# A change to a kernel

A Trainium2 kernel in raw Bass. Each change is traced through the code before it is run; then its result is given, and at the end why.

## The inputs

From the reference program:

~~~python
D_MODEL = 1024
BATCH = 1
SEQ = 256
DEPTH = 2
GRID_W = 64
CTX_LEN = 256
N_MIXERS = 4
Q_BLOCK = 128
ROPE_BASE = 10000.0
EPS = 1e-6
ADA_CHUNKS = 6
RET_HEADS = 4
RET_DK = D_MODEL // RET_HEADS
RET_DV = 2 * RET_DK
RET_CHUNK = 128
DIFF_HEADS = 8
DIFF_DH = D_MODEL // (2 * DIFF_HEADS)
DIFF_DV = 2 * DIFF_DH
NA_HEADS = 16
NA_DH = D_MODEL // NA_HEADS
NA_WIN_H = 8
NA_WIN_W = 16
MLA_HEADS = 16
MLA_Q_RANK = 256
MLA_KV_RANK = 128
MLA_NOPE = 64
MLA_ROPE = 32
MLA_V = 64
MLA_QK = MLA_NOPE + MLA_ROPE
FFN_HIDDEN = -(-8 * D_MODEL // (3 * 256)) * 256
N_MIXERS_2 = 2
D_FF = 4 * D_MODEL
CONV_WIDTH = 31
CONV_DIM = D_MODEL
MLSTM_INNER = 2 * D_MODEL
MLSTM_HEADS = 4
MLSTM_HEAD_DIM = MLSTM_INNER // MLSTM_HEADS
QKV_CONV_WIDTH = 5
CHUNK = 128
N_A = (DEPTH + 1) // 2
N_B = DEPTH // 2
ALPHA = (2 * DEPTH) ** 0.25
BETA = (8 * DEPTH) ** -0.25
LN_EPS = 1e-5
_drawn_inputs = setup_inputs
def setup_inputs(seed=0):
    out = dict(first_inputs(seed))
    for name, value in second_inputs(seed + 1).items():
        if name != "x":
            out[name + "_2"] = value
    return out
def setup_inputs(seed=0):
    import zlib
    import numpy as np
    out = dict(_drawn_inputs(seed))
    spreads = {}
    factors = {'ret_norm_g': 8.0,
     'diff_q_norm_g': 8.0,
     'diff_k_norm_g': 8.0,
     'diff_lambda': 8.0,
     'diff_subln_g': 24.052,
     'ada_b_2': 2.995,
     'conv_b_pw1_2': 8.0,
     'conv_b_dw_2': 8.0,
     'conv_ln_g_2': 35.719,
     'conv_ln_b_2': 41.824,
     'conv_b_pw2_2': 22.635,
     'ml_b_conv_2': 8.0,
     'ml_b_o_2': 26.115,
     'ml_gn_g_2': 28.546,
     'ml_skip_2': 28.586}
    for name, (base, spread) in spreads.items():
        noise = np.random.default_rng([zlib.crc32(name.encode()), seed]).standard_normal(out[name].shape)
        drawn = base * np.exp(spread * noise) if base else spread * noise
        out[name] = __import__('jax').numpy.asarray(drawn.astype(out[name].dtype))
    for name, factor in factors.items():
        out[name] = (out[name] * factor).astype(out[name].dtype)
    return out
~~~

## The kernel

This version passes the check below. Parts that the changes do not touch are left out, as marked.

~~~python
import math
from contextlib import ExitStack
import numpy as np
import concourse.bass as bass
from concourse import mybir
P = 128
D = 1024
LAT = 256
CTX = 256
TOK = LAT + CTX
DC = D // P
GRID_W = 64
RET_HEADS, RET_DK, RET_DV = 4, 256, 512
DIFF_HEADS, DIFF_DH, DIFF_DV = 8, 64, 128
FFN = 2816
FFN_C = FFN // P
MLP_HALF_C = 16
# ... lines 18 to 26 left out
ML_INNER, ML_HEADS, ML_DH, ML_TAPS = 2048, 4, 512, 5
MLC = ML_INNER // P
# ... lines 29 to 32 left out
ALPHA = 4 ** 0.25
EPS, LN_EPS = 1e-6, 1e-5
ADA_TILES = 48
PHASES = [("ret_qk", 16), ("ret_v", 16), ("ret_g", 16), ("ret_out", 16), ("ffn0_in", 44), ("ffn0_out", 22),
# ... lines 37 to 41 left out
FIRST = {}
_n = 0
for _name, _count in PHASES:
    FIRST[_name] = _n
    _n += _count
N_TILES = _n
COUNT = dict(PHASES)
MLP_PARTS = ((("mlp0a_in", "mlp0a_out", 0), ("mlp0b_in", "mlp0b_out", MLP_HALF_C)),
# ... lines 50 to 56 stand in the diff
for _t in range(MLC):
    UP += ([("g", 26 + _t)] if _t < 6 else []) + [("z", _t)]
# ... lines 59 to 65 left out
SLOTS = 4
LOOKAHEAD = SLOTS - 1
# ... lines 68 to 79 left out
SHARED = {"conv_w_hi_done": ("decay_exp", RET_HEADS),
# ... lines 81 to 97 left out
          "c4_raw": ("d_exp", 32),
          "c4_hi": ("d_score", 32),
          "lat_sum": ("ada_first4", 32),
# ... lines 101 to 115 stand in the diff
          "cin_lo_done": ("att_done", 3 * RET_HEADS),
# ... lines 117 to 136 left out
def program(nc, weights, ada, c_rows_d, x_t, ctx2_t, vecs_d, consts_d, ret_rope_d, ret_decay_d, diff_tab_d, lam_d,
# ... lines 138 to 143 left out
    MUL, ADD, SUB, MAX, MIN = ALU.mult, ALU.add, ALU.subtract, ALU.max, ALU.min
    ctx = ExitStack()
    with ctx:
        base = (nc.sbuf_base + 31) // 32 * 32
        def at(name, shape, offset, dt=F32):
            return nc.alloc_sbuf_tensor_at(name, shape, dt, offset=base + offset)
        K = 1024
        RAW = at("w_raw", [P, SLOTS, 1024], 0)
        WHI = at("w_hi", [P, SLOTS, 1024], 16 * K, F32R)
        WLO = at("w_lo", [P, SLOTS, 1024], 32 * K, F32R)
        X = at("x_res", [P, DC, TOK], 48 * K)
        H_AT, ARENA, TMP_AT, CONST_AT = 64 * K, 96 * K, 192 * K, 202 * K
        HHI = at("h_hi", [P, DC, TOK], H_AT, F32R)
        HLO = at("h_lo", [P, DC, TOK], H_AT + 16 * K, F32R)
        TMP = at("tmp", [P, 2560], TMP_AT)
        IDENT = at("ident", [P, P], CONST_AT)
        ONES = at("ones", [P, P], CONST_AT + 512)
        MOD = at("mod", [P, 4 * 2 * ADA_TILES], CONST_AT + 1024)
        VECS = at("vecs", [P, N_VEC], CONST_AT + 1024 + 1536)
        FUSE_AT = CONST_AT + 1024 + 1536 + 4 * ((N_VEC + 7) // 8 * 8)
        FUSE = at("fuse", [P, 6 * DC], FUSE_AT)
        CELL = at("cell", [P, 2], FUSE_AT + 6 * DC * 4)
# ... lines 166 to 185 left out
        RSTAT = at("ret_stat", [P, 32], H_AT + 30 * K)
# ... lines 187 to 210 left out
        DCOL = at("diff_col", [P, 256], ARENA + 88 * K)
# ... lines 212 to 222 left out
        def conv_rows(T, p, first, n=GRID_W):
            return T[:, p % CONV_RING, :].rearrange("p (r w) -> p r w", w=CONV_PITCH)[:, :, first:first + n]
        MHI = at("mlp_hi", [P, MLP_HALF_C, TOK], ARENA, F32R)
# ... lines 226 to 237 stand in the diff
        MV = at("ml_v", [P, 4, 2048], H_AT)
        BO = at("ml_b_o", [P, 4096], ARENA + 64 * K)
        MOG = at("ml_o_grp", [P, 2, 2, 1024], ARENA + 80 * K)
        XCL = at("ml_xc_lat", [P, MLC, LAT], ARENA + 64 * K)
# ... lines 242 to 245 left out
        MH = at("ml_h", [P, 2, 2048], ARENA + 32 * K)
# ... lines 247 to 257 left out
        MYHI = at("ml_y_hi", [P, MLC, LAT], ARENA, F32R)
        MYLO = at("ml_y_lo", [P, MLC, LAT], ARENA + 16 * K, F32R)
# ... lines 260 to 275 left out
        PS = [ctx.enter_context(nc.psum_tensor(f"bank{i}", [P, 512], F32)) for i in range(8)]
        sems = {}
        def S(name):
            held = SHARED[name][0] if name in SHARED else name
            if held not in sems:
                sems[held] = ctx.enter_context(nc.semaphore(held))
            return sems[held]
        def N(name, n):
            return (SHARED[name][1] if name in SHARED else 0) + n
        raw_full = [S(f"raw_full{s}") for s in range(SLOTS)]
        ada_full = [S(f"ada_full{s}") for s in range(2)]
        def vec(name, c=0, n=1):
            return VECS[:, VEC[name] + c:VEC[name] + c + n]
        def mod(layer, chunk, c, stream):
            a = layer * 2 * ADA_TILES + (chunk * DC + c) * 2 + stream
            return MOD[:, a:a + 1]
        STREAMS = ((0, slice(0, LAT)), (1, slice(LAT, TOK)))
# ... lines 293 to 312 left out
        def bank_ready(eng, ph, o, group=0):
# ... lines 314 to 317 left out
                eng.wait_ge(S("tile_done"), FIRST[ph] + COUNT[ph] // groups * (group + 1))
# ... lines 319 to 325 left out
        DO_TURNS = ((4, (0,)), (5, (1,)), (6, (2, 3)), (7, (4, 5)), (4, (6, 7)))
        block = ctx.enter_context(nc.Block())
# ... lines 328 to 396 left out
            sp.wait_ge(S("tile_done"), FIRST["ffn0_out"])
# ... lines 398 to 421 left out
        def _(pool):
# ... lines 423 to 438 left out
            pool.wait_ge(S("tile_done"), FIRST["ret_g"] + COUNT["ret_g"])
            pool.dma_start(RET_MASK[:, :, :], ret_decay_d[:, 2:4, :]).then_inc(S("mask_in"), 16)
            pool.wait_ge(S("tile_done"), FIRST["ffn0_out"] + COUNT["ffn0_out"])
# ... lines 442 to 452 left out
            pool.wait_ge(S("tile_done"), FIRST["ffn1_out"] + COUNT["ffn1_out"])
# ... lines 454 to 480 left out
            pool.wait_ge(S("tile_done"), FIRST["ml_q"] + COUNT["ml_q"])
# ... lines 482 to 494 left out
            pool.dma_start(XCL[:, :, :], xc_spill).then_inc(S("xcl_back"), 16)
            pool.wait_ge(S("ml_scores_done"), ML_HEADS)
            pool.dma_start(MZ2[:, :, :], z_spill).then_inc(S("z_back"), 16)
            for c in range(MLC):
                pool.wait_ge(S("ml_y_hi"), c + 1)
                pool.tensor_tensor(MYLO[:, c, :], tmp(c % 4, LAT), MYHI[:, c, :].bitcast(F32), SUB)\
# ... lines 501 to 506 stand in the diff
            mm = nc.tensor.matmul
            def split_mm(out, lhs, rhs, start, stop):
                mm(out, lhs[0], rhs[0], start=start, stop=False)
                mm(out, lhs[0], rhs[1], start=False, stop=False)
                return mm(out, lhs[1], rhs[0], start=False, stop=stop)
            def w(slot, a, n):
                return WHI[:, slot, a:a + n], WLO[:, slot, a:a + n]
            def half_rows(g0, banks, m, j, between):
                for s in range(LOOKAHEAD):
                    pe.wait_ge(S("w_lo_done"), g0 + s + 1)
# ... lines 517 to 528 left out
                            last.then_inc(S("tile_done"), 1)
            def half_cols(ph, hi, lo, ready, ready_base, bank_left, j, tail, steps):
                g0, n = FIRST[ph], COUNT[ph]
                for k in range(n - tail):
                    slot = (g0 + k) % SLOTS
# ... lines 534 to 542 left out
                    last.then_inc(S("tile_done"), 1)
# ... lines 544 to 560 left out
                        last.then_inc(S("tile_done"), tail)
# ... lines 562 to 581 left out
            def ln_steps(i, j, xbase):
# ... lines 583 to 589 left out
                if i == DC - 1:
                    for n in range(DC - 3, DC):
                        lat_square_sum(n, 1, j)
                    for c in range(DC):
                        pe.wait_ge(S("x_upd"), xbase + c + 1)
                        last = mm(PS[3][:, L_COLS], ONES[:, :], X[:, c, C_COLS], start=c == 0, stop=c == DC - 1)
                    last.then_inc(S("ln_sum_done"), 1)
            def ln_between(k, q):
# ... lines 598 to 604 stand in the diff
                def tile(t, i, s):
                    slot, bank = (g0 + s) % SLOTS, s % 8
                    pe.wait_ge(S("w_lo_done"), t + (g0 + 1))
# ... lines 608 to 615 stand in the diff
                    last.then_inc(S("tile_done"), 1)
                for s in range(LOOKAHEAD):
                    if half is None:
                        pe.wait_ge(S("w_lo_done"), g0 + s + 1)
                    pe.wait_ge(S(free[s % kinds]), granted + s // kinds + 1)
                if upd0 is not None:
                    pe.wait_ge(S("x_upd"), upd0 + LOOKAHEAD)
# ... lines 623 to 630 left out
                            last.then_inc(S("tile_done"), 1)
# ... lines 632 to 640 left out
            def gemm_cols(ph, T, hi, lo, ready, ready_base, bank_left=None):
# ... lines 642 to 653 left out
                    last.then_inc(S("tile_done"), 1)
# ... lines 655 to 668 left out
                    last.then_inc(S("tile_done"), 1)
            def square_sums(q, T, bank):
                for c in range(DC):
                    pe.wait_ge(S("sq_done"), q * DC + c + 1)
                    mm(PS[bank][:, 0:T], ONES[:, :], tmp(3 + c % 2, T), start=c == 0, stop=c == DC - 1)\
                        .then_inc(S("sq_used"), 1)
            def feature_sums(z, T, ready, ready_base, bank):
                for c in range(DC):
                    pe.wait_ge(S(ready), ready_base + c + 1)
                    last = mm(PS[bank][:, 0:T], ONES[:, :], z[:, c, 0:T], start=c == 0, stop=c == DC - 1)
                last.then_inc(S("ln_sum_done"), 1)
# ... lines 680 to 774 left out
                    last.then_inc(S("tile_done"), 1)
# ... lines 776 to 862 left out
                    last.then_inc(S("tile_done"), 1)
# ... lines 864 to 895 left out
                last.then_inc(S("tile_done"), 1)
# ... lines 897 to 921 left out
                        last.then_inc(S("tile_done"), 1)
# ... lines 923 to 933 left out
                conv_feature_sum(c)
# ... lines 935 to 953 stand in the diff
                        pe.wait_ge(S("w_lo_done"), g0 + n_half * half + s + 1)
                        if half == 0:
                            pe.wait_ge(S("mlp_free"), free0 + 2 * s + 2)
# ... lines 957 to 996 stand in the diff
                        out_tokens(done + COUNT[ph_in] - 8, before + 8)
                    elif n:
                        half_cols(ph_out, mhi, mlo, "mlp_free", before + 8, relu_left, 3, 2,
                                  lambda i: ln_steps(i, 3, xbase + 16))
                    else:
                        gemm_cols(ph_out, T, mhi, mlo, "mlp_free", before + 8, relu_left)
# ... lines 1003 to 1016 left out
            for n in range(LOOKAHEAD, COUNT["up"]):
                kind, t = UP[n]
                slot = (g0 + n) % SLOTS
                pe.wait_ge(S("w_lo_done"), g0 + n + 1)
                if kind == "g":
                    jc, ih = t // 2, t % 2
                    for half in range(2):
                        bank = PS[4 + 2 * ih + half]
# ... lines 1025 to 1037 left out
                last.then_inc(S("tile_done"), 1)
# ... lines 1039 to 1094 left out
                    last.then_inc(S("tile_done"), 1)
# ... lines 1096 to 1118 left out
                    last.then_inc(S("tile_done"), 1)
# ... lines 1120 to 1157 left out
            for h in range(ML_HEADS):
# ... lines 1159 to 1168 left out
                for n, (d, t, keys) in enumerate(parts):
# ... lines 1170 to 1172 left out
                    for i, j in enumerate(keys):
                        last = mm(PS[6 + n % 2][:, :], MPT(h, d)[:, j, t * P:(t + 1) * P],
                                  MV2[:, j, 512 * h:512 * (h + 1)], start=i == 0, stop=i == len(keys) - 1)
# ... lines 1176 to 1191 stand in the diff
            def f(out, in_, func, **kw):
                return nc.scalar.activation(out, in_, func, **kw)
            own = Chain(act, S("act_own"))
            def hi(n, slot, first=False):
                act.wait_ge(raw_full[slot], raw_full_value(n, slot))
                if not first:
                    act.wait_ge(S("tile_done"), n - LOOKAHEAD)
                f(WHI[:, slot, :], RAW[:, slot, :], ACT.Copy).then_inc(S("w_hi_done"), 1)
            def hi_ahead(ph, t, s):
                n0 = FIRST[ph] + LOOKAHEAD
                hi(t + n0, (n0 + s) % SLOTS, first=isinstance(t, int) and t + n0 < SLOTS)
            def weights_only(ph, less=0):
                tiles(act, COUNT[ph] - less, SLOTS, lambda t, i, s: hi_ahead(ph, t, s))
# ... lines 1205 to 1209 left out
            def squares(q, T, z, ready, ready_base, bank=0):
                for c in range(DC):
                    act.wait_ge(S(ready), ready_base + c + 1)
                    if c >= 2:
                        act.wait_ge(S("sq_used"), q * DC + c - 1)
                    f(tmp(3 + c % 2, T), z[:, c, 0:T], ACT.Square).then_inc(S("sq_done"), 1)
                f(CELL[:, 1:2], ONES[:, 0:1], ACT.Sqrt)
                std(q, T, bank, 1 if bank else 0)
            def h_hi(m, T, shift):
                for c in range(DC):
                    act.wait_ge(S("raw_done"), m * DC + c + 1)
                    for st, cols in STREAMS[:T // LAT]:
                        last = f(HHI[:, c, cols], hbuf(c)[:, cols], ACT.Identity, bias=shift(c, st))
                    last.then_inc(S("h_hi_done"), 1)
# ... lines 1224 to 1283 left out
            def fused_shift(c, st):
                return FUSE[:, 2 * DC + 2 * c + st:2 * DC + 2 * c + st + 1]
# ... lines 1286 to 1323 left out
                act.wait_ge(S("tile_done"), t + (FIRST["ret_g"] + 1))
# ... lines 1325 to 1371 left out
                        act.wait_ge(S("tile_done"), t + (FIRST[ph] + 1))
# ... lines 1373 to 1393 left out
                act.wait_ge(S("tile_done"), FIRST["diff_qk"] + t + 1)
# ... lines 1395 to 1465 left out
                    act.wait_ge(S("tile_done"), FIRST["pw1"] + t + 1)
# ... lines 1467 to 1478 left out
            for c in range(DC):
# ... lines 1480 to 1483 left out
                f(HHI[:, c, :], tmp(c % 2), ACT.Copy).then_inc(S("cz_hi_done"), 1)
            weights_only("pw2", 1)
# ... lines 1486 to 1497 stand in the diff
                    def tile(t, i, s):
                        hi_ahead(ph, t, s)
                        act.wait_ge(S("tile_done"), t + (FIRST[ph] + 1))
                        act.wait_ge(S("mlp_free"), t + (before + 7))
                        f(tmp(3 + s % 2, T), PS[s][:, 0:T], ACT.Relu).then_inc(S("m_relu_done"), 1)
                        act.wait_ge(S("m_relu_done"), t + (done + 1))
# ... lines 1504 to 1528 left out
                    act.wait_ge(S("tile_done"), FIRST["up"] + n + 1)
                    f(XMHI[:, t, :], PS[t % 4][:, :], ACT.Copy).then_inc(S("up_hi_done"), 1)
                elif kind == "z":
                    act.wait_ge(S("tile_done"), FIRST["up"] + n + 1)
# ... lines 1533 to 1565 left out
            act.wait_ge(S("tile_done"), FIRST["ml_k"])
# ... lines 1567 to 1604 left out
            last.then_inc(S("exp_m_done"), 1)
# ... lines 1606 to 1621 stand in the diff
            V = nc.vector
            own = Chain(dve, S("dve_own"))
            def lo(n, slot):
                dve.wait_ge(S("w_hi_done"), n + 1)
                V.tensor_tensor(WLO[:, slot, :], RAW[:, slot, :], WHI[:, slot, :].bitcast(F32), SUB)\
                    .then_inc(S("w_lo_done"), 1)
# ... lines 1628 to 1650 left out
            def weights_only(ph, n_ada=0, g0=0, area=None, less=0):
                def both(t, i, s):
                    lo_ahead(ph, t, s)
                    ada_tile(t, i, s, SLOTS, g0, area)
                tiles(dve, n_ada, SLOTS, both)
                tiles(dve, COUNT[ph] - less - n_ada, SLOTS, lambda t, i, s: lo_ahead(ph, t + n_ada, s + n_ada))
# ... lines 1657 to 1690 left out
            def residual(ph, T, layer, gate, x0):
                for o in range(DC):
                    bank_ready(dve, ph, o)
                    for st, cols in streams(T):
                        last = V.scalar_tensor_tensor(X[:, o, cols], PS[o][:, cols], mod(layer, gate, o, st),
                                                      X[:, o, cols], MUL, ADD)
                    last.then_inc(S("x_upd"), 1)
                dve.wait_ge(S("x_upd"), x0 + DC)
# ... lines 1699 to 1703 left out
                        dve.wait_ge(S("tile_done"), FIRST[ph] + COUNT[ph] - tail)
# ... lines 1705 to 1719 left out
                    dve.wait_ge(S("tile_done"), FIRST[ph] + COUNT[ph])
# ... lines 1721 to 1797 left out
                    V.tensor_tensor(X[:, c, C_COLS], X[:, c, C_COLS], tmp(2)[:, C_COLS], SUB).then_inc(S("z_centered"), 1)
# ... lines 1799 to 1810 left out
                    V.tensor_tensor(z[:, c, 0:T], z[:, c, 0:T], tmp(2, T), SUB).then_inc(S("z_centered"), 1)
# ... lines 1812 to 1814 left out
                V.scalar_tensor_tensor(a, x, -1.0, x, MUL, MAX).then_inc(S("ls_abs"), 1)
# ... lines 1816 to 1860 left out
                dve.wait_ge(S("tile_done"), FIRST["ret_qk"] + t + 1)
# ... lines 1862 to 1960 left out
                        dve.wait_ge(S("tile_done"), t + (FIRST[ph] + t0 + 1))
# ... lines 1962 to 2151 left out
                dve.wait_ge(S("tile_done"), FIRST["pw1"] + t + 1)
# ... lines 2153 to 2183 left out
            def norm_gains(g, b, j, layer, first):
                a = layer * 2 * ADA_TILES
                sc, sh = (MOD[:, a + 2 * DC * k:a + 2 * DC * (k + 1)] for k in (first + 1, first))
                gain, bias = vec(g, 8 * j, DC), vec(b, 8 * j, DC)
                f_gain, f_bias = FUSE[:, 0:2 * DC], FUSE[:, 2 * DC:4 * DC]
                a_gain, a_bias = FUSE[:, 4 * DC:5 * DC], FUSE[:, 5 * DC:6 * DC]
                for st in range(2):
                    V.tensor_tensor(f_gain[:, st::2], sc[:, st::2], gain, MUL)
                    V.tensor_tensor(f_bias[:, st::2], sc[:, st::2], bias, MUL)
                V.tensor_scalar(a_gain, gain, ALPHA, None, MUL)
                own(V.tensor_scalar(a_bias, bias, ALPHA, None, MUL))
                own(V.tensor_tensor(f_bias, f_bias, sh, ADD))
            for c in range(DC):
                for st, cols in STREAMS:
                    g = mod(2, 2, c, st)
                    own(V.tensor_tensor(FUSE[:, 0:1], vec("b_pw2", c), g, MUL))
                    last = V.tensor_scalar(X[:, c, cols], X[:, c, cols], ALPHA, FUSE[:, 0:1], MUL, ADD)
# ... lines 2201 to 2229 stand in the diff
                        tok_centered(t, half)
# ... lines 2231 to 2236 stand in the diff
                    return f_gain[:, 2 * c + st:2 * c + st + 1]
                def bias_of(c, st):
                    return f_bias[:, 2 * c + st:2 * c + st + 1]
                if half is not None:
                    ph, n, gate = half
                    ln_halves(ph, q, m, n, ln, 2, gate, gain_of, bias_of)
                    return
                layer_norm(ln, q, T, X)
                modulate(m, T, gain_of, bias_of)
            def keep_x(c, T):
                own(V.tensor_tensor(X[:, c, 0:T], X[:, c, 0:T], tmp(2, T), MUL))
                a_gain, a_bias = FUSE[:, 4 * DC:5 * DC], FUSE[:, 5 * DC:6 * DC]
                own(V.tensor_scalar(X[:, c, 0:T], X[:, c, 0:T], a_gain[:, c:c + 1], a_bias[:, c:c + 1], MUL, ADD))
            def weights_and_keep(ph, T, n_ada=0, g0=0, area=None):
                for t in range(COUNT[ph]):
# ... lines 2252 to 2254 left out
                    if 4 <= t < 4 + DC:
                        keep_x(t - 4, T)
# ... lines 2257 to 2264 stand in the diff
                        lo_ahead(ph, t, s)
# ... lines 2266 to 2268 left out
                        dve.wait_ge(S("m_relu_done"), t + (done + 1))
# ... lines 2270 to 2278 left out
                    elif j == 0:
# ... lines 2280 to 2285 left out
                        norm_gains("ln2_g", "ln2_b", 0, 3, 0)
# ... lines 2287 to 2307 stand in the diff
                    norm_modulate(ln + 1, q + 1, 6, T, (ph_out, 3, 5))
# ... lines 2309 to 2327 left out
            dve.wait_ge(S("tile_done"), FIRST["up"] + COUNT["up"])
# ... lines 2329 to 2512 left out
            for h in range(ML_HEADS):
                z, r = MH[:, 1, 512 * h:512 * (h + 1)], ML_HEADS + h
# ... lines 2515 to 2536 stand in the diff
    pos = np.arange(LAT)
# ... lines 2538 to 2540 left out
def _constants():
# ... lines 2542 to 2558 left out
    block = (p[:, None] // DIFF_DH == p[None, :] // DIFF_DH).astype(f32)
# ... lines 2560 to 2574 left out
    return np.stack([a, b], axis=1).reshape(-1, P, 1024)
def _cols(w):
    k, n = w.shape
    return w.reshape(k // P, P, n // 1024, 1024).transpose(2, 0, 1, 3).reshape(-1, P, 1024)
def _col_halves(w):
    return w.reshape(-1, 2, P, 2, 512).transpose(3, 0, 2, 1, 4).reshape(-1, P, 1024)
# ... lines 2581 to 2583 left out
    return np.stack([kinds[kind][t] for kind, t in UP])
def _chunks(v):
    return v.reshape(-1, P).T
def kernel(**inputs):
# ... lines 2588 to 2594 left out
    def mlp(j):
        w1 = _rows(a["mlp_w1_2"][j])
        if j:
            return [w1, _col_halves(a["mlp_w2_2"][j])]
        w2 = _cols(a["mlp_w2_2"][j])
        return [w1[:16], w2[:16], w1[16:], w2[16:]]
    ret, diff, pw1 = a["ret_w_in"][0], a["diff_w_in"][0], a["conv_w_pw1_2"][0]
    up = a["ml_w_up_2"][0]
    diff_rows = _rows(diff[:, :2048])
    parts = [_rows(ret[:, :2048]), _cols(ret[:, 2048:4096]), _rows(ret[:, 4096:]), _cols(a["ret_w_out"][0]),
# ... lines 2605 to 2611 stand in the diff
                                                                 a["ada_w_2"][0], a["ada_w_2"][1])])
# ... lines 2613 to 2653 left out
    assert vecs.shape == (P, N_VEC)
# ... lines 2655 to 2661 stand in the diff
              "w_gate": w_gate, "sel": sel, "ln_rows": ln_rows}
# ... lines 2663 to 2671 left out
~~~

## The check

Each version is built for the chip and then run in the instruction-level simulator with its race detector on. The run must end, and the outputs must be finite and agree with the reference within bounds. A version can fail by a data race, a semaphore race, a deadlock, NaN or inf, wrong values, a read of memory that it has not written, or a refusal by the build. The simulator fills memory that was never written with NaN and refuses most reads of bytes that still belong to an earlier tile.

## Change 1, to the kernel above

~~~diff
--- before.py
+++ after.py
@@ -50,7 +50,7 @@
              (("mlp1_in", "mlp1_out", 2 * MLP_HALF_C),))
 BANK_PHASES = [("ret_v", 2, 8), ("ret_out", 1, 8), ("ffn0_out", 1, 8), ("diff_v", 1, 8), ("diff_out", 1, 8),
                ("ffn1_out", 1, 8), ("pw2", 1, 8), ("mlp0a_out", 1, 8), ("mlp0b_out", 1, 8), ("ml_v", 2, 8),
-               ("ml_o", 4, 4), ("ml_k", 2, 8), ("ml_q", 2, 8), ("down", 1, 8)]
+               ("ml_o", 4, 4), ("ml_k", 2, 8), ("ml_q", 2, 8)]
 UP = [("x", 0), ("x", 1), ("x", 2)]
 for _t in range(3, MLC):
     UP += [("g", 2 * (_t - 3)), ("g", 2 * (_t - 3) + 1), ("x", _t)]
@@ -101,15 +101,23 @@
           "lat_centered": ("ada_first5", 32),
           "x_part": ("ada_first6", 32),
           "ctx_bank": ("ada_first7", 32),
-          "g2_diag": ("d_max", 32),
-          "g2_rows": ("d_p", 16),
-          "g2_copied": ("d_pt", 16),
+          "g_diag": ("d_max", 32),
+          "g_rows": ("d_p", 16),
+          "g_copied": ("d_pt", 16),
           "x_turned": ("d_tr", 16),
-          "y_tok": ("d_pv", 16),
-          "tok_var": ("do_hi_done", 5),
-          "tok_std": ("ls_abs", 2),
+          "zn_turned": ("d_tr", 17),
+          "down_tok": ("d_pv", 16),
+          "y_tok": ("d_pv", 19),
+          "down_var": ("do_hi_done", 5),
+          "tok_var": ("do_hi_done", 7),
+          "down_std": ("ls_abs", 2),
+          "tok_std": ("ls_abs", 4),
           "tok_out": ("ls_u", 2),
-          "x_kept": ("ls_ln", 2),
+          "down_nmr": ("ls_ln", 2),
+          "zn_act": ("ls_exp", 2),
+          "zn_dve": ("d_exp", 40),
+          "f0_hi": ("d_p", 20),
+          "f1_hi": ("d_score", 40),
           "ln_rows_in": ("tri_in", 16),
           "conv_w_lo_done": ("decay_used", RET_HEADS),
           "cin_hi_done": ("on_done", 4 * RET_HEADS),
@@ -226,12 +234,20 @@
         MLO = at("mlp_lo", [P, MLP_HALF_C, TOK], ARENA + 32 * K, F32R)
         MHI1 = at("mlp1_hi", [P, 2 * MLP_HALF_C, LAT], ARENA, F32R)
         MLO1 = at("mlp1_lo", [P, 2 * MLP_HALF_C, LAT], ARENA + 32 * K, F32R)
-        LNROWS = at("ln_rows", [P, 2, 1024], ARENA + 64 * K)
-        G2ROW = at("g2_row", [P, 2, 512], ARENA + 72 * K)
-        ZTOK = at("z_tok", [P, 2, 2, 512], ARENA + 76 * K)
-        G2DIAG = at("g2_diag", [P, DC, P], ARENA + 84 * K)
-        ZSTAT = at("z_stat", [P, 2, 12], ARENA + 88 * K)
-        ZCOL = at("z_col", [P, 2, 4], ARENA + 89 * K)
+        ZD = at("z_down", [P, 2, 2, 512], ARENA + 64 * K)
+        LNROWS = at("ln_rows", [P, 4, 1024], ARENA + 72 * K)
+        ZTOK = at("z_tok", [P, 2, 2, 512], ARENA + 88 * K)
+        GDIAG = at("g_diag", [P, 2 * DC, P], H_AT + 16 * K)
+        SPARE = at("h_spare", [P, DC, TOK], H_AT)
+        ZCOLS = at("z_cols", [P, 64], H_AT + 31 * K)
+        ZSTAT = ZCOLS[:, 0:24].rearrange("p (t n) -> p t n", t=2)
+        ZCOL = ZCOLS[:, 32:40].rearrange("p (t n) -> p t n", t=2)
+        def gate_row(g, half):
+            a = (4, 0)[g] + 2 * half
+            return SPARE[:, a:a + 2, LAT:TOK]
+        def halves(T):
+            return T.rearrange("p (a n) -> p a n", a=2)
+        FRAW = [TMP[:, 1024 * t:1024 * (t + 1)].rearrange("p (c n) -> p c n", c=DC) for t in range(2)]
         XMHI = at("xm_hi", [P, MLC, TOK], ARENA, F32R)
         XMLO = at("xm_lo", [P, MLC, TOK], ARENA + 32 * K, F32R)
         MZ = at("ml_z", [P, MLC, LAT], ARENA + 64 * K)
@@ -501,6 +517,12 @@
                     .then_inc(S("ml_y_lo"), 1)
             pool.wait_ge(S("ml_y_raw"), MLC)
             pool.dma_start(LNROWS[:, :, :], ln_rows_d).then_inc(S("ln_rows_in"), 16)
+            for t in range(1, LOOKAHEAD):
+                n = FIRST["mlp1_in"] + t
+                pool.wait_ge(S("w_lo_done"), n)
+                pool.wait_ge(S("w_hi_done"), n + 1)
+                pool.tensor_tensor(WLO[:, n % SLOTS, :], RAW[:, n % SLOTS, :], WHI[:, n % SLOTS, :].bitcast(F32), SUB)\
+                    .then_inc(S("w_lo_done"), 1)
             relu_lo(1, LAT)
         @block.tensor
         def _(pe):
@@ -598,7 +620,7 @@
                 if 1 <= k < 5:
                     for i in (2 * k - 2, 2 * k - 1):
                         ctx_square_sum(q, i)
-            def gemm_rows(ph, T, m, free, body=8, granted=0, upd0=None, half=None, bank_left=None):
+            def gemm_rows(ph, T, m, free, body=8, granted=0, upd0=None, half=None):
                 g0, kinds = FIRST[ph], len(free)
                 for name in free:
                     pe.sem_inc(S(name), 8 // kinds)
@@ -608,8 +630,6 @@
                     pe.wait_ge(S(free[s % kinds]), i * (body // kinds) + (granted + s // kinds + 1))
                     if upd0 is not None and isinstance(t, int) and t < 8:
                         pe.wait_ge(S("x_upd"), upd0 + t + 1)
-                    if bank_left is not None and isinstance(t, int) and t < 8:
-                        bank_left(t)
                     for k in range(DC):
                         last = split_mm(PS[bank][:, 0:T], w(slot, k * P, P), (HHI[:, k, 0:T], HLO[:, k, 0:T]),
                                         k == 0, k == DC - 1)
@@ -935,19 +955,19 @@
             square_sums(4, TOK, 7)
             pe.wait_ge(S("std_done"), 5)
             half_cols("pw2", HHI, HLO, "cz_lo_done", 0, None, 2, 2, lambda i: ln_steps(i, 2, 32))
-            def g2_rows_left(t):
-                if t >= 6:
-                    pe.wait_ge(S("g2_copied"), N("g2_copied", t - 5))
+            def tok_block(ph, hi, lo, half, s, t, stop):
+                n_half = COUNT[ph] // 2
+                slot = (FIRST[ph] + n_half * half + s) % SLOTS
+                tok = slice(t * P, (t + 1) * P)
+                for kk in range(2):
+                    k = 2 * s + kk
+                    last = split_mm(PS[2 * t + half][:, :], (hi[:, k, tok], lo[:, k, tok]),
+                                    w(slot, 512 * kk, 512), k == 0, stop and kk == 1)
+                return last
             def out_tokens(relu0, free0):
                 g0, n_half = FIRST["mlp1_out"], MLP_HALF_C
-                def block(half, s, t, start, stop):
-                    slot = (g0 + n_half * half + s) % SLOTS
-                    tok = slice(t * P, (t + 1) * P)
-                    for kk in range(2):
-                        k = 2 * s + kk
-                        last = split_mm(PS[2 * t + half][:, :], (MHI1[:, k, tok], MLO1[:, k, tok]),
-                                        w(slot, 512 * kk, 512), start and kk == 0, stop and kk == 1)
-                    return last
+                def block(half, s, t):
+                    return tok_block("mlp1_out", MHI1, MLO1, half, s, t, s == n_half - 1)
                 for half in range(2):
                     tail = 0 if half == 0 else LOOKAHEAD
                     for s in range(n_half - tail):
@@ -957,40 +977,32 @@
                         for t in range(2):
                             if s == 0:
                                 pe.wait_ge(S("m_relu_done"), relu0 + 2 * t + half + 1)
-                            last = block(half, s, t, s == 0, s == n_half - 1)
-                            if s == n_half - 1 and t == 0:
-                                last.then_inc(S("y_tok"), 1)
+                            last = block(half, s, t)
                         last.then_inc(S("tile_done"), 1)
-                    if half == 0:
-                        pe.wait_ge(S("x_kept"), N("x_kept", 1))
-                        pe.wait_ge(S("m_relu_done"), relu0 + 8)
-                        for t in range(2):
-                            for c in range(DC):
-                                last = nc.tensor.transpose(PS[4 + 2 * t + c // 4][:, c % 4 * P:(c % 4 + 1) * P],
-                                                           X[:, c, t * P:(t + 1) * P], IDENT[:, :])
-                        last.then_inc(S("x_turned"), 1)
                 for s in range(n_half - LOOKAHEAD, n_half):
                     pe.wait_ge(S("w_lo_done"), g0 + n_half + s + 1)
-                    last = block(1, s, 0, False, s == n_half - 1)
+                    last = block(1, s, 0)
                 last.then_inc(S("y_tok"), 1)
                 for s in range(n_half - LOOKAHEAD, n_half):
-                    last = block(1, s, 1, False, s == n_half - 1)
+                    last = block(1, s, 1)
                 last.then_inc(S("y_tok"), 1)
+            def turn_normed():
+                for t in range(2):
+                    pe.wait_ge(S("zn_dve"), N("zn_dve", t + 1))
+                    pe.wait_ge(S("zn_act"), N("zn_act", t + 1))
+                    for c in range(DC):
+                        last = nc.tensor.transpose(PS[4 + 2 * t + c // 4][:, c % 4 * P:(c % 4 + 1) * P],
+                                                   ZD[:, t, c // 4, c % 4 * P:(c % 4 + 1) * P], IDENT[:, :])
+                        if c % 2:
+                            last.then_inc(S("zn_turned"), 1)
             def mlp(j, T, q, m, xbase):
                 if j:
-                    feature_sums(X, T, "x_upd", xbase, 0)
-                    square_sums(q, T, 1)
-                    pe.wait_ge(S("g2_diag"), N("g2_diag", 1))
-                    for half in range(2):
-                        mm(PS[6 + half][:, :], ONES[:, :], G2DIAG[:, 4 * half:4 * half + 4, :]
-                           .rearrange("p c n -> p (c n)"), start=True, stop=True).then_inc(S("g2_rows"), 1)
-                    pe.wait_ge(S("std_done"), q + 1)
+                    turn_normed()
                 mhi, mlo = (MHI, MLO) if j == 0 else (MHI1, MLO1)
                 for n, (ph_in, ph_out, done) in enumerate(MLP_PARTS[j]):
                     before = done + 8 * (2 * j + n)
                     gemm_rows(ph_in, T, m, ["mlp_free"], granted=before, upd0=xbase + 8 if n else None,
-                              half=None if j or n else (2, lambda k: ln_between(k, q)),
-                              bank_left=g2_rows_left if j else None)
+                              half=None if j or n else (2, lambda k: ln_between(k, q)))
                     def relu_left(o, n=done + COUNT[ph_in] - 8):
                         pe.wait_ge(S("m_relu_done"), n + o + 1)
                     if j:
@@ -1176,16 +1188,51 @@
                     last.then_inc(S("ml_num"), 1)
                 if h + 2 < ML_HEADS:
                     ml_scores(h + 2)
-            pe.wait_ge(S("hn_done"), 8)
-            for f in range(MLC):
+            pe.wait_ge(S("g_diag"), N("g_diag", 1))
+            for n, bank in enumerate((0, 2, 1, 3)):
+                mm(PS[bank][:, :], ONES[:, :], GDIAG[:, 4 * n:4 * n + 4, :].rearrange("p c n -> p (c n)"),
+                   start=True, stop=True).then_inc(S("g_rows"), 1)
+            def turn_h(f):
                 if f >= 4:
                     pe.wait_ge(S("ml_y_done"), f - 3)
                 for t in range(2):
-                    last = nc.tensor.transpose(PS[f % 4][:, t * P:(t + 1) * P], MH[:, t, f * P:(f + 1) * P],
+                    last = nc.tensor.transpose(PS[4 + f % 4][:, t * P:(t + 1) * P], MH[:, t, f * P:(f + 1) * P],
                                                IDENT[:, :])
                 last.then_inc(S("hn_tr"), 1)
-            pe.wait_ge(S("ml_y_done"), 16)
-            gemm_cols("down", LAT, MYHI, MYLO, "ml_y_lo", 0)
+            g0, n_half = FIRST["down"], MLC // 2
+            def down_block(half, s, t):
+                return tok_block("down", MYHI, MYLO, half, s, t, s == n_half - 1)
+            pe.wait_ge(S("hn_done"), 8)
+            for f in range(4):
+                turn_h(f)
+            for s in range(n_half):
+                for f in range(4 + 2 * s, min(6 + 2 * s, MLC)):
+                    turn_h(f)
+                pe.wait_ge(S("w_lo_done"), g0 + s + 1)
+                pe.wait_ge(S("ml_y_lo"), 2 * s + 2)
+                for t in range(2):
+                    if s == 0:
+                        pe.wait_ge(S("g_copied"), N("g_copied", t + 1))
+                    last = down_block(0, s, t)
+                last.then_inc(S("tile_done"), 1)
+            pe.wait_ge(S("ml_y_done"), MLC)
+            for t in range(2):
+                for c in range(DC):
+                    last = nc.tensor.transpose(PS[4 + 2 * t + c // 4][:, c % 4 * P:(c % 4 + 1) * P],
+                                               X[:, c, t * P:(t + 1) * P], IDENT[:, :])
+            last.then_inc(S("x_turned"), 1)
+            pe.wait_ge(S("g_copied"), N("g_copied", 4))
+            for s in range(n_half - LOOKAHEAD):
+                pe.wait_ge(S("w_lo_done"), g0 + n_half + s + 1)
+                for t in range(2):
+                    last = down_block(1, s, t)
+                last.then_inc(S("tile_done"), 1)
+            for s in range(n_half - LOOKAHEAD, n_half):
+                pe.wait_ge(S("w_lo_done"), g0 + n_half + s + 1)
+                last = down_block(1, s, 0)
+            last.then_inc(S("down_tok"), 1)
+            for s in range(n_half - LOOKAHEAD, n_half):
+                down_block(1, s, 1).then_inc(S("tile_done"), 1)
             mlp(1, LAT, 7, 7, 32 + 8 + 16)
         @block.scalar
         def _(act):
@@ -1486,12 +1533,6 @@
             def mlp(j, T, q, m, ln):
                 if j == 0:
                     ln_halves("pw2", q, m, 2, ln, fused_shift)
-                else:
-                    squares(q, T, X, "z_centered", ln * DC, 1)
-                    h_hi(m, T, fused_shift)
-                    for half in range(2):
-                        act.wait_ge(S("g2_rows"), N("g2_rows", half + 1))
-                        f(G2ROW[:, half, :], PS[6 + half][:, :], ACT.Copy).then_inc(S("g2_copied"), 1)
                 mhi = MHI if j == 0 else MHI1
                 for n, (ph, ph_out, done) in enumerate(MLP_PARTS[j]):
                     before = done + 8 * (2 * j + n)
@@ -1606,16 +1647,67 @@
             for h in range(1, ML_HEADS):
                 for d in range(2):
                     ml_exps(h, d)
+            act.wait_ge(S("ml_scores_done"), ML_HEADS)
+            for g in range(2):
+                for c in range(DC):
+                    last = f(GDIAG[:, DC * g + c, :], IDENT[:, :], ACT.Copy, scale=mod(3, (2, 5)[g], c, 0))
+            last.then_inc(S("g_diag"), 1)
+            f(CELL[:, 1:2], ONES[:, 0:1], ACT.Sqrt)
             act.wait_ge(S("ret_var"), 17)
             f(GN_VAR, GN_VAR, ACT.Sqrt).then_inc(S("ret_std"), 1)
             act.wait_ge(S("ret_nmr"), 17)
             for h in range(ML_HEADS):
                 z = MH[:, 0, 512 * h:512 * (h + 1)]
                 f(z, z, ACT.Identity, scale=GN_RSTD[:, h:h + 1], bias=GN_NMR[:, h:h + 1]).then_inc(S("hn_done"), 1)
-            for c in range(MLC):
+            def copy_gate_row(n):
+                act.wait_ge(S("g_rows"), N("g_rows", n + 1))
+                f(gate_row(n // 2, n % 2), halves(PS[(0, 2, 1, 3)[n]][:, :]), ACT.Copy).then_inc(S("g_copied"), 1)
+            def y_hi(c):
                 act.wait_ge(S("ml_y_raw"), c + 1)
                 f(MYHI[:, c, :], tmp(c % 4, LAT), ACT.Copy).then_inc(S("ml_y_hi"), 1)
-            weights_only("down")
+            for n in range(2):
+                copy_gate_row(n)
+            for c in range(6):
+                y_hi(c)
+            for n in range(2, 4):
+                copy_gate_row(n)
+            for t in range(COUNT["down"] - 2):
+                hi_ahead("down", t, t)
+                if t < 5:
+                    y_hi(6 + 2 * t)
+                    y_hi(7 + 2 * t)
+            def down_root(t):
+                act.wait_ge(S("down_var"), N("down_var", t + 1))
+                f(ZCOL[:, t, 2:3], ZCOL[:, t, 1:2], ACT.Sqrt, bias=vec("eps", 1)).then_inc(S("down_std"), 1)
+            def down_normed(t):
+                act.wait_ge(S("down_nmr"), N("down_nmr", t + 1))
+                f(ZD[:, t, 1, :], ZD[:, t, 1, :], ACT.Identity, scale=ZCOL[:, t, 3:4], bias=ZCOL[:, t, 0:1])\
+                    .then_inc(S("zn_act"), 1)
+            def fused_gain(c):
+                return FUSE[:, 2 * c:2 * c + 1]
+            def turned(t, c):
+                return PS[4 + 2 * t + c // 4][:, c % 4 * P:(c % 4 + 1) * P]
+            def first_features(g):
+                act.wait_ge(S("zn_turned"), N("zn_turned", g + 1))
+                for c in (2 * g, 2 * g + 1):
+                    f(FRAW[0][:, c, :], turned(0, c), ACT.Identity, scale=fused_gain(c), bias=fused_shift(c, 0))
+                    last = f(HHI[:, c, 0:P], turned(0, c), ACT.Identity, scale=fused_gain(c), bias=fused_shift(c, 0))
+                last.then_inc(S("f0_hi"), 1)
+            hi_ahead("down", 14, 14)
+            down_root(0)
+            down_normed(0)
+            hi_ahead("down", 15, 15)
+            for g in range(2):
+                first_features(g)
+            down_root(1)
+            first_features(2)
+            down_normed(1)
+            first_features(3)
+            for g in range(4):
+                act.wait_ge(S("zn_turned"), N("zn_turned", 4 + g + 1))
+                for c in (2 * g, 2 * g + 1):
+                    last = f(HHI[:, c, P:LAT], turned(1, c), ACT.Identity, scale=fused_gain(c), bias=fused_shift(c, 0))
+                last.then_inc(S("f1_hi"), 1)
             mlp(1, LAT, 7, 7, 3)
         @block.vector
         def _(dve):
@@ -2201,29 +2293,31 @@
                     own(last)
             norm_gains("ln1_g", "ln1_b", 0, 2, 3)
             weights_only("pw2", less=2)
-            def tok_sum(t, half):
-                z = ZTOK[:, t, half, :]
-                own(V.tensor_tensor(z, PS[2 * t + half][:, :], G2ROW[:, half, :], MUL))
-                own(V.tensor_tensor(z, z, PS[4 + 2 * t + half][:, :], ADD))
-            def tok_stats(t, half):
-                own(V.bn_stats(ZSTAT[:, t, 6 * half:6 * half + 6], ZTOK[:, t, half, :]))
+            def tok_sum(z, g, t, half, rest):
+                z = z[:, t, half, :]
+                own(V.tensor_tensor(halves(z), halves(PS[2 * t + half][:, :]), gate_row(g, half), MUL))
+                own(V.tensor_tensor(z, z, rest, ADD))
+            def tok_stats(z, t, half):
+                own(V.bn_stats(ZSTAT[:, t, 6 * half:6 * half + 6], z[:, t, half, :]))
+            def turned(t, half):
+                return PS[4 + 2 * t + half][:, :]
             def tok_var(t):
                 V.bn_aggr(ZCOL[:, t, 0:2], ZSTAT[:, t, :]).then_inc(S("tok_var"), 1)
             def tok_centered(t, half):
                 z = ZTOK[:, t, half, :]
-                V.scalar_tensor_tensor(z, z, ZCOL[:, t, 0:1], LNROWS[:, 0, 512 * half:512 * half + 512], SUB, MUL)
+                V.scalar_tensor_tensor(z, z, ZCOL[:, t, 0:1], LNROWS[:, 2, 512 * half:512 * half + 512], SUB, MUL)
             def tok_out(t, half):
                 z = ZTOK[:, t, half, :]
-                V.scalar_tensor_tensor(z, z, ZCOL[:, t, 3:4], LNROWS[:, 1, 512 * half:512 * half + 512], MUL, ADD)\
+                V.scalar_tensor_tensor(z, z, ZCOL[:, t, 3:4], LNROWS[:, 3, 512 * half:512 * half + 512], MUL, ADD)\
                     .then_inc(S("tok_out"), 1)
             def tok_rstd(t):
                 dve.wait_ge(S("tok_std"), N("tok_std", t + 1))
                 own(V.reciprocal(ZCOL[:, t, 3:4], ZCOL[:, t, 2:3]))
             def tok_norm():
                 for t in range(2):
-                    dve.wait_ge(S("y_tok"), N("y_tok", t + 2))
-                    tok_sum(t, 1)
-                    tok_stats(t, 1)
+                    dve.wait_ge(S("y_tok"), N("y_tok", t + 1))
+                    tok_sum(ZTOK, 1, t, 1, ZD[:, t, 1, :])
+                    tok_stats(ZTOK, t, 1)
                     tok_var(t)
                     dve.wait_ge(S("tok_var"), N("tok_var", t + 1))
                     for half in range(2):
@@ -2231,6 +2325,38 @@
                     tok_rstd(t)
                     for half in range(2):
                         tok_out(t, half)
+            def mlp_residual(t, half):
+                z, cols = ZD[:, t, half, :], slice(512 * half, 512 * half + 512)
+                own(V.scalar_tensor_tensor(z, z, ALPHA, LNROWS[:, 0, cols], MUL, MUL))
+                own(V.scalar_tensor_tensor(z, LNROWS[:, 1, cols], ALPHA, z, MUL, ADD))
+            def down_norm(t):
+                tok_sum(ZD, 0, t, 1, turned(t, 1))
+                tok_stats(ZD, t, 1)
+                V.bn_aggr(ZCOL[:, t, 0:2], ZSTAT[:, t, :]).then_inc(S("down_var"), 1)
+                dve.wait_ge(S("down_var"), N("down_var", t + 1))
+                dve.wait_ge(S("down_std"), N("down_std", t + 1))
+                own(V.reciprocal(ZCOL[:, t, 3:4], ZCOL[:, t, 2:3]))
+                own(V.scalar_tensor_tensor(ZCOL[:, t, 0:1], ZCOL[:, t, 0:1], -1.0, ZCOL[:, t, 3:4], MUL, MUL))
+                dve.sem_inc(S("down_nmr"), 1)
+                V.tensor_scalar(ZD[:, t, 0, :], ZD[:, t, 0, :], ZCOL[:, t, 3:4], ZCOL[:, t, 0:1], MUL, ADD)\
+                    .then_inc(S("zn_dve"), 1)
+            def down_features():
+                for g in range(2):
+                    part = slice(4 * g, 4 * g + 4)
+                    dve.wait_ge(S("f0_hi"), N("f0_hi", 2 * g + 2))
+                    V.tensor_tensor(HLO[:, part, 0:P], FRAW[0][:, part, :], HHI[:, part, 0:P].bitcast(F32), SUB)
+                for g in range(5):
+                    if g < 4:
+                        dve.wait_ge(S("zn_turned"), N("zn_turned", 4 + g + 1))
+                        for c in (2 * g, 2 * g + 1):
+                            own(V.tensor_scalar(FRAW[1][:, c, :], turned(1, c // 4)[:, c % 4 * P:(c % 4 + 1) * P],
+                                                FUSE[:, 2 * c:2 * c + 1], FUSE[:, 2 * DC + 2 * c:2 * DC + 2 * c + 1],
+                                                MUL, ADD))
+                    if g:
+                        part = slice(2 * g - 2, 2 * g)
+                        dve.wait_ge(S("f1_hi"), N("f1_hi", g))
+                        V.tensor_tensor(HLO[:, part, P:LAT], FRAW[1][:, part, :], HHI[:, part, P:LAT].bitcast(F32), SUB)\
+                            .then_inc(S("h_lo_done"), 2)
             def norm_modulate(ln, q, m, T, half=None):
                 f_gain, f_bias = FUSE[:, 0:2 * DC], FUSE[:, 2 * DC:4 * DC]
                 def gain_of(c, st):
@@ -2257,8 +2383,10 @@
             def mlp(j, T, q, m, ln, x0):
                 layer = 2 + j
                 if j:
-                    norm_gains("ln1_g", "ln1_b", j, layer, 3)
-                norm_modulate(ln, q, m, T, None if j else ("pw2", 2, 2))
+                    down_features()
+                    dve.wait_ge(S("w_lo_done"), FIRST["mlp1_in"] + LOOKAHEAD)
+                else:
+                    norm_modulate(ln, q, m, T, ("pw2", 2, 2))
                 for n, (ph, ph_out, done) in enumerate(MLP_PARTS[j]):
                     before = done + 8 * (2 * j + n)
                     def tile(t, i, s):
@@ -2287,21 +2415,17 @@
                         for t in range(8, COUNT[ph_out] - 2):
                             lo_ahead(ph_out, t, t)
                     else:
+                        dve.wait_ge(S("ln_rows_in"), N("ln_rows_in", 16))
                         for t in range(COUNT[ph_out] - LOOKAHEAD):
                             lo_ahead(ph_out, t, t)
-                            if 4 <= t < 4 + DC:
-                                keep_x(t - 4, T)
-                            if t == 4 + DC:
-                                dve.sem_inc(S("x_kept"), 1)
+                            if 4 <= t < 8:
+                                mlp_residual((t - 4) // 2, t % 2)
+                            if t == 18:
+                                dve.wait_ge(S("tile_done"), FIRST[ph_out] + MLP_HALF_C)
                             if t in (18, 21):
-                                if t == 18:
-                                    dve.wait_ge(S("tile_done"), FIRST[ph_out] + MLP_HALF_C)
-                                    dve.wait_ge(S("x_turned"), N("x_turned", 1))
-                                    dve.wait_ge(S("g2_copied"), N("g2_copied", 2))
-                                tok_sum(t // 3 - 6, 0)
+                                tok_sum(ZTOK, 1, t // 3 - 6, 0, ZD[:, t // 3 - 6, 0, :])
                             if t in (19, 22):
-                                tok_stats(t // 3 - 6, 0)
-                        dve.wait_ge(S("ln_rows_in"), N("ln_rows_in", 16))
+                                tok_stats(ZTOK, t // 3 - 6, 0)
                     if j == 0 and n == 0:
                         residual(ph_out, T, layer, 5, x0 + 8 * n)
                 if j == 0:
@@ -2515,22 +2639,36 @@
                 V.tensor_scalar(z, z, GN_RSTD[:, r:r + 1], GN_NMR[:, r:r + 1], MUL, ADD).then_inc(S("hn_done"), 1)
             dve.wait_ge(S("z_back"), 16)
             dve.wait_ge(S("xcl_back"), N("xcl_back", 16))
-            for c in range(MLC):
+            def y_chunk(c):
                 y = tmp(c % 4, LAT)
                 if c >= 4:
                     dve.wait_ge(S("ml_y_lo"), c - 3)
                 dve.wait_ge(S("hn_tr"), c + 1)
-                V.scalar_tensor_tensor(y, PS[c % 4][:, 0:LAT], vec("gn_g", c), XCL[:, c, :], MUL, ADD)\
+                V.scalar_tensor_tensor(y, PS[4 + c % 4][:, 0:LAT], vec("gn_g", c), XCL[:, c, :], MUL, ADD)\
                     .then_inc(S("ml_y_done"), 1)
                 dve.wait_ge(S("ml_y_done"), c + 1)
                 V.tensor_tensor(y, y, MZ2[:, c, :], MUL).then_inc(S("ml_y_raw"), 1)
-            for t in range(COUNT["down"]):
+            for c in range(6):
+                y_chunk(c)
+            for t in range(COUNT["down"] - 2):
                 lo_ahead("down", t, t)
-                if t == 4:
-                    for c in range(DC):
-                        last = V.tensor_scalar(G2DIAG[:, c, :], IDENT[:, :], mod(3, 5, c, 0), None, MUL)
-                    last.then_inc(S("g2_diag"), 1)
-            residual("down", LAT, 3, 2, 56)
+                if t < 5:
+                    y_chunk(6 + 2 * t)
+                    y_chunk(7 + 2 * t)
+                if t == 5:
+                    norm_gains("ln1_g", "ln1_b", 1, 3, 3)
+                if t == 9:
+                    dve.wait_ge(S("tile_done"), FIRST["down"] + MLC // 2)
+                    dve.wait_ge(S("x_turned"), N("x_turned", 1))
+                    dve.wait_ge(S("g_copied"), N("g_copied", 4))
+                if t in (9, 11):
+                    tok_sum(ZD, 0, t // 2 - 4, 0, turned(t // 2 - 4, 0))
+                if t in (10, 12):
+                    tok_stats(ZD, t // 2 - 5, 0)
+            dve.wait_ge(S("down_tok"), N("down_tok", 1))
+            down_norm(0)
+            dve.wait_ge(S("tile_done"), FIRST["down"] + COUNT["down"])
+            down_norm(1)
             mlp(1, LAT, 7, 7, 3, 64)
 def _rope_angles(quarter):
     inv = np.power(np.float32(10000.0), -np.arange(quarter, dtype=np.float32) / np.float32(quarter))
@@ -2605,7 +2743,7 @@
              *ffn(0), diff_rows[8:], diff_rows[:8], _cols(diff[:, 2048:]), _cols(a["diff_w_out"][0]), *ffn(1),
              _pairs(_rows(pw1[:, D:]), _rows(pw1[:, :D])), _cols(a["conv_w_pw2_2"][0]), *mlp(0),
              _up(up, a["ml_w_q_2"][0]), _cols(a["ml_w_v_2"][0]), _cols(a["ml_w_o_2"][0]),
-             _cols(a["ml_w_k_2"][0]), _cols(a["ml_w_q_2"][0]), _cols(a["ml_w_down_2"][0]), *mlp(1)]
+             _cols(a["ml_w_k_2"][0]), _cols(a["ml_w_q_2"][0]), _col_halves(a["ml_w_down_2"][0]), *mlp(1)]
     weights = np.concatenate(parts)
     assert weights.shape[0] == N_TILES
     ada = np.concatenate([w.T.reshape(ADA_TILES, P, D) for w in (a["ada_w"][0], a["ada_w"][1],
@@ -2655,7 +2793,8 @@
     consts, ret_rope, ret_decay, diff_tab, sel = _constants()
     lam = np.broadcast_to(a["diff_lambda"][0].reshape(1, 256), (P, 256))
     b_o = np.broadcast_to(a["ml_b_o_2"][0].reshape(1, 4096), (P, 4096))
-    ln_rows = np.broadcast_to(np.stack([a["ln2_g_2"][1], a["ln2_b_2"][1]])[None], (P, 2, D))
+    ln_rows = np.stack([a["ln1_g_2"][1], a["ln1_b_2"][1], a["ln2_g_2"][1], a["ln2_b_2"][1]])
+    ln_rows = np.broadcast_to(ln_rows[None], (P, 4, D))
     w_gate = a["ml_w_gate_2"][0].reshape(3, MLC, P, 16).transpose(2, 0, 1, 3).reshape(P, 3, 256)
     arrays = {"weights": weights, "ada": ada, "c_rows": c_rows, "x_t": x_t, "ctx2_t": ctx2_t, "vecs": vecs, "consts": consts,
               "ret_rope": ret_rope, "ret_decay": ret_decay, "diff_tab": diff_tab, "lam": lam, "b_o": b_o,
~~~

### Trace

1. The hunks in order:
- BANK_PHASES loses `down`.
- SHARED: `g_diag`, `g_rows` and `g_copied` replace the g2 names. New bases are `zn_turned` (d_tr,17), `down_tok` (d_pv,16), `y_tok` (d_pv,19), `down_var`/`tok_var` (do_hi_done 5/7), `down_std`/`tok_std` (ls_abs 2/4), `down_nmr` (ls_ln,2), `zn_act` (ls_exp,2), `zn_dve` (d_exp,40), `f0_hi` (d_p,20) and `f1_hi` (d_score,40).
- Buffers: ZD, LNROWS (4 rows), ZTOK, GDIAG, SPARE, ZCOLS and FRAW.
- Pool: `w_lo_done` for mlp1_in tiles 1 and 2.
- PE: `tok_block`, shorter `out_tokens`, `turn_normed`, gate rows into banks 0-3, token-major `down`.
- ACT: GDIAG, gate rows, `y_hi` interleaved, roots, normed halves, features.
- DVE: `tok_sum` with arguments, `mlp_residual`, `down_norm`, `down_features`, a new mlp(1) prologue and out loop, a new down loop.
- Host: `_col_halves` for down, four ln rows.

2. Buffers. ZD is ARENA+64K..72K, LNROWS 72K..88K, ZTOK 88K..96K, ending where TMP begins. The `ln_rows` DMA would overwrite XCL (64K..80K). Pool waits `ml_y_raw` 16 first, and that increment follows every XCL read in `y_chunk`. GDIAG is 16*128*4 = 8K at H_AT+16K. ZCOLS is 256 bytes at H_AT+31K, which in HLO is chunk 7 from column 256, and mlp(1) writes HLO columns 0:256 only. Gate rows take columns 256:512 of chunks 0-7 of the HHI area, while HHI is written in 0:256. No overlap. Whether MV is still read when ACT fills GDIAG depends on omitted lines. ACT waits `ml_scores_done` 4, and the visible value matmuls read MV2, whose address is omitted.

3. Weight ring through `down` (COUNT 16, g0 = FIRST["down"]). DVE's `range(14)` handles tiles g0+3..g0+16, so its last is mlp1_in tile 0. Pool waits `w_lo_done` >= FIRST["mlp1_in"]+1, then +2, and does tiles 1 and 2. DVE resumes only after `dve.wait_ge(S("w_lo_done"), FIRST["mlp1_in"] + LOOKAHEAD)`. Increments from the two engines are thus ordered. Closed.

4. Does `down` block itself? Half 0 yields 8 `tile_done`, half 1 s=0..4 yields 5, and the last three t=1 blocks yield 3: 16. DVE t=13 needs ACT's hi of tile g0+16, which needs `tile_done` g0+13, posted at s=4. PE then needs `w_lo_done` g0+16 for s=7; tile g0+15 comes from t=12. ACT's `hi_ahead("down", 14, 14)` needs g0+14, posted by PE without any later ACT work. Closed.

5. `y_chunk` against `turn_h`. First trips: chunks 0-3 need turns 0-3, issued before the loop. Chunks 4 and 5 need turns 4 and 5, issued at s=0 before the block. Chunk 4 needs `ml_y_lo` 1, through `y_hi(0)`, after ACT's two gate copies, which need only `g_rows`. At t=2, chunks 10 and 11 need turns at s=3, so blocks s=0..2 need tiles up to g0+2 and `ml_y_lo` 6, all earlier. At t=4, chunk 15 needs turn 15 at s=5, with tile g0+4 and `ml_y_lo` 10. Done. `g_copied` 3 and 4 follow `y_hi(5)`, before the ring loop. No cycle.

6. Banks 4-7 are retaken by X transposes after `pe.wait_ge(S("ml_y_done"), MLC)`, and that increment sits on the PSUM read itself. Banks 1 and 3 wait `g_copied` 4. DVE's `tok_sum` waits `x_turned` and half-0 `tile_done`. The t=0 half-1 sum waits `down_tok` 1, posted after block (1,7,0). Ordered.

7. The normalised turn. `turn_normed` increments `zn_turned` after each odd c, so after c=1 PE writes c=2,3 in the same bank while a reader may start. For t=1, ACT and DVE also both read bank 6 after the same count. Is this a bank collision? Columns are disjoint between PE and a reader, but the Trainium skill's PSUM page says two engines on one bank and quadrant collide even at disjoint columns, reads with reads included. On silicon this is a real exposure. Whether the race detector works per bank or per byte the printed lines do not show. It remains a possible earlier failure under B.

8. Feature buffers. FRAW[1] covers TMP floats 1024..2047, overlapping `tmp(3)`. ACT's relu writes there only after `tile_done` of mlp1_in, which needs all HLO pieces. Those pieces are posted by `.then_inc(S("h_lo_done"), 2)` on the FRAW[1] reads, 4*2 = 8 in total. HLO for the first 128 columns has no increment of its own, but precedes these on DVE's strict FIFO. PSUM inputs are one per instruction, legal for VectorE.

9. Shared semaphore bases, counted. `g_rows`: 16 + 4 = 20, the base of `f0_hi`. `x_turned`: 16 + 1 = 17, the base of `zn_turned`. `down_var`: 5 + 2 = 7. `down_std`: 2 + 2 = 4. All agree. `down_tok`: base 16, and the only increment is PE's single `last.then_inc(S("down_tok"), 1)` after the t=0 blocks. The t=1 blocks increment `tile_done` instead. So `d_pv` stands at 17, while the table says `"y_tok": ("d_pv", 19)`.

10. Could `y_tok` supply the missing two? Before the change the base was 16, with three increments: one at half 0, s == n_half-1, t == 0, and two at the end. The waits were N(y_tok, t+2) = 18 and 19. The change removes the half-0 increment, leaving exactly the two `last.then_inc(S("y_tok"), 1)` lines at the end of `out_tokens`. `d_pv` therefore goes 17 -> 18 -> 19.

11. The waiter: `dve.wait_ge(S("y_tok"), N("y_tok", t + 1))`. At t=0 this is 19+1 = 20, at t=1 it is 21. Could an omitted line add to `d_pv`? In the version that passes, `d_pv` held 16 when `y_tok` started. A smaller value would have hung at the wait for 19; a larger one would have let DVE read the half-1 sums before the last PE blocks. The diff adds no other increment of that semaphore. The maximum is 19, so the wait for 20 is never met. The call of `tok_norm` is in omitted lines, but it is the only printed reader of the half-1 output sums.

12. Other places. `mlp_residual` rewrites ZD after DVE has itself seen all of `zn_turned`, and waits `ln_rows_in` first. `_col_halves` gives [half, s] tiles with two 512-wide pieces, as `w(slot, 512 * kk, 512)` reads them. These close.

13. Weighing. The `y_tok` base leaves DVE waiting for 20 on a semaphore that ends at 19, on every schedule, so the final normalisation never starts. The shared-bank accesses of step 7 come earlier in time, but only a bank-granular detector would report them. The forecast is a hang at `tok_norm(0)`, with a bank conflict as the alternative.

Verdict before the run: it deadlocks (chance of passing: 4 in 100).

### Result

The version failed with a data race.

~~~text
PsumBankConflict: PSUM bank conflict (core 0): Activation READ(bank4) and the earlier PE WRITE(bank4) both use PSUM bank 4, partitions 0-31, and nothing orders them: the earlier instruction is PE instruction #13462 and engine Activation is only synchronized with PE instructions through #13460.
Prior Instruction I-16335 :  PE Matmult out=[dt.float32@bank4_set+384:[[512, 128], [1, 128]]] in=[dt.float32@ident_56_set:[[128, 128], [1, 128]], dt.float32@z_down_124_set+384:[[2048, 128], [1, 128]]] start_tensor_calc=True stop_tensor_calc=True is_transpose=True tile_size=(128, 128) tile_position=(0, 0)  update:S[d_tr]++1
Current Instruction I-20826 : ACT Activation wait:S[d_tr]>=18 out=[dt.float32@tmp_55_set:[[2560, 128], [1, 128]]] in=[dt.float32@bank4_set:[[512, 128], [1, 128]], dt.float32@fuse_60_set+16:[[48, 128], [1, 1]], dt.float32@fuse_60_set:[[48, 128], [1, 1]], 0] func=ActivationFunctionType.Identity 
~~~

## Trying a fix

Step 7 found this fault. `turn_normed` posts `zn_turned` at c=1, so `S[d_tr]>=18` frees Activation I-20826 to read bank4 column 0, while PE I-16335, the c=3 transpose at bank4+384, remains unordered. Bank 6 and 7 reads by ACT and DVE, and the `y_tok` base of step 9, need repair too.

~~~diff
--- before.py
+++ after.py
@@ -108,5 +108,5 @@
           "zn_turned": ("d_tr", 17),
           "down_tok": ("d_pv", 16),
-          "y_tok": ("d_pv", 19),
+          "y_tok": ("d_pv", 17),
           "down_var": ("do_hi_done", 5),
           "tok_var": ("do_hi_done", 7),
@@ -117,4 +117,5 @@
           "zn_act": ("ls_exp", 2),
           "zn_dve": ("d_exp", 40),
+          "f1_raw": ("d_exp", 42),
           "f0_hi": ("d_p", 20),
           "f1_hi": ("d_score", 40),
@@ -994,5 +995,5 @@
                         last = nc.tensor.transpose(PS[4 + 2 * t + c // 4][:, c % 4 * P:(c % 4 + 1) * P],
                                                    ZD[:, t, c // 4, c % 4 * P:(c % 4 + 1) * P], IDENT[:, :])
-                        if c % 2:
+                        if c % 4 == 3:
                             last.then_inc(S("zn_turned"), 1)
             def mlp(j, T, q, m, xbase):
@@ -1689,5 +1690,5 @@
                 return PS[4 + 2 * t + c // 4][:, c % 4 * P:(c % 4 + 1) * P]
             def first_features(g):
-                act.wait_ge(S("zn_turned"), N("zn_turned", g + 1))
+                act.wait_ge(S("zn_turned"), N("zn_turned", g // 2 + 1))
                 for c in (2 * g, 2 * g + 1):
                     f(FRAW[0][:, c, :], turned(0, c), ACT.Identity, scale=fused_gain(c), bias=fused_shift(c, 0))
@@ -1705,7 +1706,7 @@
             first_features(3)
             for g in range(4):
-                act.wait_ge(S("zn_turned"), N("zn_turned", 4 + g + 1))
+                act.wait_ge(S("f1_raw"), N("f1_raw", g + 1))
                 for c in (2 * g, 2 * g + 1):
-                    last = f(HHI[:, c, P:LAT], turned(1, c), ACT.Identity, scale=fused_gain(c), bias=fused_shift(c, 0))
+                    last = f(HHI[:, c, P:LAT], FRAW[1][:, c, :], ACT.Copy)
                 last.then_inc(S("f1_hi"), 1)
             mlp(1, LAT, 7, 7, 3)
@@ -2348,9 +2349,10 @@
                 for g in range(5):
                     if g < 4:
-                        dve.wait_ge(S("zn_turned"), N("zn_turned", 4 + g + 1))
+                        dve.wait_ge(S("zn_turned"), N("zn_turned", 2 + g // 2 + 1))
                         for c in (2 * g, 2 * g + 1):
                             own(V.tensor_scalar(FRAW[1][:, c, :], turned(1, c // 4)[:, c % 4 * P:(c % 4 + 1) * P],
                                                 FUSE[:, 2 * c:2 * c + 1], FUSE[:, 2 * DC + 2 * c:2 * DC + 2 * c + 1],
                                                 MUL, ADD))
+                        dve.sem_inc(S("f1_raw"), 1)
                     if g:
                         part = slice(2 * g - 2, 2 * g)
~~~

Each turned bank is now announced once, after its fourth transpose, giving four counts. For the second token block only DVE reads PSUM, and ACT rounds `FRAW[1]` from SBUF after `f1_raw`. Two `zn_dve` counts put the `f1_raw` base at 42; one `down_tok` count puts `y_tok` at 17, met by 18 and 19. No wait cycle appears. Left-out waits in `gemm_rows`, or another user of `d_exp`, remain the risk. Chance of passing: 77 in 100.

The patched version passed the check.

The run confirms that the patched version builds, ends and agrees with the reference in the simulator; it was not run on a chip. The patch cures the fault rather than quieting the check. It gives up the reads that began after two transposes, and ACT now waits for DVE's `FRAW[1]`. The `f1_raw` and `y_tok` hunks were not run alone, so no run shows that either is needed. The bases 42 and 17 rest partly on left-out lines.

## Why change 1 failed

By the Trainium skill's PSUM page, two engines must be ordered per bank and quadrant; disjoint columns do not help. Before the change the transposes of X were announced by one `x_turned`, after the last of them, so DVE never read a bank still being filled. On a chip, where the accesses overlap, the page reports `PSUM_COLLISION`, status 1004 and wrong read data for a TensorE write against a ScalarE read.

The trace in hindsight. Step 7 found the fault, then left it open with "Whether the race detector works per bank or per byte the printed lines do not show". The result answers that for this checker: it reports a write and a read that share a bank but no column. Step 13 then put the hang first, although `turn_normed` runs before mlp(1)'s matmuls and the half-1 output sums come last.

The `y_tok` arithmetic of steps 9 to 11 agrees with the patched version, where base 19 becomes 17 and the waits are 18 and 19 against a final 19. The failing run stopped before that wait, so no run shows the hang itself.

Step 8 closed the first 128 columns of HLO on "strict FIFO". They carry no increment of their own, and the patched version keeps those lines and passes, so this is no fault for the check.

To carry over. When a producer's increment is made finer than one PSUM bank, check that no other engine is let into a bank and quadrant by a count reached while the producer still has writes to it, and that readers on two engines released by the same count, with nothing else ordering them, do not share one. Rank faults by which instruction is met first in program flow.
